# A change to a kernel

A Trainium2 kernel in raw Bass. Each change is traced through the code before it is run; then its result is given, and at the end why.

## The inputs

From the reference program:

~~~python
D_MODEL = 1024
BATCH = 1
SEQ = 256
DEPTH = 2
N_EVEN = (DEPTH + 1) // 2
N_ODD = DEPTH // 2
D_FF = 2816
NORM_EPS = 1e-6
ATTN_HEADS = 8
HEAD_DIM = 64
ATTN_WIDTH = ATTN_HEADS * HEAD_DIM
ROT_DIM = HEAD_DIM // 4
ROPE_THETA = 500000.0
MOBA_BLOCK = 256
MOBA_TOPK = 3
MOBA_Q_CHUNK = 32
LRU_WIDTH = 512
LRU_HEADS = 8
LRU_HEAD_DIM = LRU_WIDTH // LRU_HEADS
LRU_CONV = 4
LRU_C = 8.0
AB_IN = 3 * ATTN_WIDTH + 2 * LRU_WIDTH
AB_OUT = ATTN_WIDTH + LRU_WIDTH
SC_WIDTH = D_MODEL
SC_CONV = 3
D_MIX = D_MODEL
S5_WIDTH = D_MIX // 2
S5_GROUP_CH = 16
S5_GROUPS = S5_WIDTH // S5_GROUP_CH
S5_STATE = 64
S5_CHUNK = 128
GLA_WIDTH = D_MIX - S5_WIDTH
GLA_HEADS = 4
GLA_DK = GLA_WIDTH // 2
GLA_HEAD_K = GLA_DK // GLA_HEADS
GLA_HEAD_V = GLA_WIDTH // GLA_HEADS
GLA_GATE_RANK = 16
GLA_GATE_TAU = 16.0
GLA_CHUNK = 64
IN_SPLITS = (S5_WIDTH, S5_WIDTH + GLA_DK, S5_WIDTH + 2 * GLA_DK, S5_WIDTH + 2 * GLA_DK + GLA_WIDTH, S5_WIDTH + 2 * GLA_DK + 2 * GLA_WIDTH)
N_EXPERTS = 8
def setup_inputs(seed=0):
    out = dict(first_inputs(seed))
    for name, value in second_inputs(seed + 1).items():
        if name != "x":
            out[name + "_2"] = value
    return out
def setup_inputs(seed=0):
    import zlib
    import numpy as np
    out = dict(_drawn_inputs(seed))
    spreads = {}
    factors = {'lru_gate_a_b': 7.186,
     'lru_gate_x_b': 7.593,
     'mod_b_2': 3.749,
     's5_lam_re_2': 64.0,
     's5_lam_im_2': 29.344,
     's5_log_dt_2': 32.472,
     's5_b_re_2': 33.512,
     's5_b_im_2': 43.824,
     's5_c_re_2': 46.816,
     's5_c_im_2': 40.544,
     's5_b_glu_2': 51.32,
     'gla_b_alpha_2': 8.0,
     'gla_head_gain_2': 5.431,
     'moe_b_router_2': 4.804,
     'ln_ffn_b_2': 3.464}
    for name, (base, spread) in spreads.items():
        noise = np.random.default_rng([zlib.crc32(name.encode()), seed]).standard_normal(out[name].shape)
        drawn = base * np.exp(spread * noise) if base else spread * noise
        out[name] = jnp.asarray(drawn.astype(out[name].dtype))
    for name, factor in factors.items():
        out[name] = (out[name] * factor).astype(out[name].dtype)
    return out
~~~

## The kernel

This version passes the check below. Parts that the changes do not touch are left out, as marked.

~~~python
from contextlib import ExitStack
import numpy as np
import concourse.bass as bass
from concourse import mybir
F32 = mybir.dt.float32
F32R = mybir.dt.float32r
I32 = mybir.dt.int32
ALU = mybir.AluOpType
ACT = mybir.ActivationFunctionType
AX = mybir.AxisListType
P = 128
S = 256
NT = S // P
D = 1024
KD = D // P
# ... lines 16 to 38 left out
for name, n in [("c", KD), ("norm_pre", 6 * KD), ("conv_w", 16), ("conv_b", 4), ("ga_b", 4),
                ("gx_b", 4), ("lam", 4), ("c_conv", 3 * KD), ("mod_b", 96), ("s5_d", 8),
                ("glu_b", 8), ("alpha_b", 4), ("re", 32), ("im", 32), ("ldt", 32)]:
# ... lines 42 to 63 left out
def program(nc, A, out):
    with ExitStack() as ctx:
        def sb(name, shape, dt=F32):
            return ctx.enter_context(nc.sbuf_tensor(name, shape, dt))
        def sem(name):
            return ctx.enter_context(nc.semaphore(name))
# ... lines 70 to 85 left out
        small = sb("small", [P, 264])
        s5p = sb("s5p", [P, 27, 32])
# ... lines 88 to 91 left out
        PA = ctx.enter_context(nc.psum_tensor("acc", [P, 4, 512], F32))
        PB = ctx.enter_context(nc.psum_tensor("work", [P, 4, 512], F32))
        def C(name, i=0, n=1):
            return col[:, COLS[name][0] + i:COLS[name][0] + i + n]
# ... lines 96 to 176 left out
        gu_hi, d_hi, gu_lo, d_lo = sem("gu_hi"), sem("d_hi"), sem("gu_lo"), sem("d_lo")
        gu_used, d_used = sem("gu_used"), sem("d_used")
        dve_step, pool_step = sem("dve_step"), sem("pool_step")
        small_ready, c_act_done = sem("small_ready"), sem("c_act_done")
        par_exp, par_angle, par_trig, par_ready = (sem("par_" + n) for n in ("exp", "angle", "trig", "ready"))
# ... lines 182 to 187 left out
        y_first, ident_in, xt_raw = sem("y_first"), sem("ident_in"), sem("xt_raw")
        xn_done, xt_ps, xt_f, xt_h, xt_l = (sem(n) for n in ("xn_done", "xt_ps", "xt_f", "xt_h", "xt_l"))
        t_evac = sem("t_evac")
        mix_h, mix_l = sem("mix_h"), sem("mix_l")
        gt_ps = sem("gt_ps")
        a = {n: sem("ab_" + n) for n in (
            "v_sb", "rot", "roped", "scores", "masked", "nmax", "exp", "probs", "pT", "pT_sb", "av",
# ... lines 195 to 223 left out
        def s5_input(r, c):
            return PA[:, 2 * ((r + 1) % 2) + c, :]
# ... lines 226 to 229 left out
        def c_bank(n, i):
            return (PA if n % 2 else PB)[:, i, 0:S]
        def turned(t, k):
            if t == 0:
                return PB[:, k // 4, (k % 4) * P:(k % 4 + 1) * P]
            bank = (PB[:, 2, :], PB[:, 3, :], PA[:, 0, :], PA[:, 1, :])[k // 2]
            return bank[:, (k % 2) * P:(k % 2 + 1) * P]
        TURNS = [(0, range(0, 4)), (0, range(4, 8))] + [(1, range(2 * j, 2 * j + 2)) for j in range(4)]
        def in_ln(b):
            m = 48 * ((b - SECOND) // 2) + 24 * (b % 2)
            if b == len(SUBS) - 1:
                return lambda k: (C("conv_w", 8 + k), C("conv_w", k))
# ... lines 242 to 244 left out
        def _(sp):
# ... lines 246 to 249 left out
            def load(n, dyn=0, at=None):
                k, at = n % 2, n if at is None else at
                ge(sp, gu_lo, n - 1, dyn)
# ... lines 253 to 272 left out
            def load_moe_gu(i, dyn=0):
                k, n = i % 4, N0 + i
                if i < 2:
                    sp.wait_ge(gu_lo, n - 1)
                elif i < 4:
                    sp.wait_ge(s["ysum"], 8)
                else:
                    ge(sp, gu_lo, n - 3, dyn)
# ... lines 281 to 306 left out
        def _(act):
            def hi_gu(n, dyn=0):
                k = n % 2
                act.wait_ge(gu_landed[k], dyn * 8 + 16 * (n // 2 + 1))
                ge(act, gu_used, n - 1, dyn)
                act.activation(wh_gu[k][:, :, :, :].rearrange("p a k n -> p (a k n)"), raw_gu[k][:, :],
                               ACT.Copy).then_inc(gu_hi, 1)
            def hi_d(n, dyn=0):
                k = n % 2
                act.wait_ge(d_landed[k], dyn * 8 + 16 * (n // 2 + 1))
                ge(act, d_used, n - 1, dyn)
                act.activation(wh_d[k][:, :], raw_d[k][:, :], ACT.Copy).then_inc(d_hi, 1)
            def hi(n, dyn=0):
                hi_gu(n, dyn)
                hi_d(n, dyn)
# ... lines 322 to 338 left out
            def pre(b):
                if b < SECOND:
# ... lines 341 to 351 left out
                    if b == 0:
                        act.wait_ge(cols_in, 16)
                        hi_gu(0)
                    for j, (t, ks) in enumerate(TURNS):
                        act.wait_ge(xt_ps, 6 * b + j + 1)
                        for k in ks:
                            last = act.activation(XH[:, k, t * P:(t + 1) * P], turned(t, k), ACT.Copy,
                                                  scale=C("norm_pre", 8 * b + k))
                        last.then_inc(xt_h, 1)
                    if b == 0:
                        act.activation(c_act, C("c", 0, KD), ACT.Silu).then_inc(c_act_done, 1)
                        hi_d(0)
# ... lines 364 to 400 left out
            def post(b):
                load_table(ACT.Sqrt)
                if b < SECOND:
                    for t in range(NT):
                        act.wait_ge(gained, 2 * b + t + 1)
                        squares(t, tile2(PA[:, 2 * t:2 * t + 2, :]))
# ... lines 407 to 411 left out
                    for t in range(NT):
                        act.wait_ge(mean_done, 2 * (b - SECOND) + t + 1)
                        squares(t, TMP[:, t, :], nmu[:, t:t + 1])
                        root(eps_ln, t)
            def ffn(n0, dyn, nf):
                def steps(at):
                    for n in (n0, n0 + 1):
                        hi_gu(n + 1, at)
                        ge(act, gu_used, n + 1, at)
                        act.activation(SG[n % 2], PB[:, n % 2, 0:S], ACT.Silu).then_inc(silu_done, 1)
                        hi_d(n + 1, at)
                if n0 == 0:
                    steps(0)
                with act.Fori(1 if n0 == 0 else 0, nf // 2) as j:
                    steps(dyn + j * 2)
            def mix_hi(dst, src):
                act.activation(dst, src, ACT.Copy).then_inc(mix_h, 1)
# ... lines 429 to 434 stand in the diff
                act.activation(s5p[:, 10, :], s5p[:, 5, :], ACT.Sin).then_inc(par_trig, 1)
                act.activation(s5p[:, 11, :], s5p[:, 6, :], ACT.Sin).then_inc(par_trig, 1)
                act.activation(s5p[:, 12, :], s5p[:, 5, :], ACT.Sin, scale=0.5).then_inc(par_trig, 1)
                act.activation(lru_t[2], lru_t[1], ACT.Ln).then_inc(par_trig, 1)
            def ab(b):
                U = START[b]
                def keep(i, dst, used, count):
                    act.wait_ge(used, count)
                    act.activation(dst, PB[:, i % 4, 0:S], ACT.Copy).then_inc(t_evac, 1)
                def sigmoids(gate):
                    dst, bias = ((RR, "ga_b"), (II, "gx_b"))[gate]
                    for t in range(4):
                        act.wait_ge(a["gates"], 4 * gate + t + 1)
                        act.activation(dst[:, t * S:(t + 1) * S], PA[:, t, 0:S], ACT.Sigmoid,
                                       bias=C(bias, t)).then_inc(a["sig"], 1)
                x = [LX[:, k, 4:260] for k in range(4)]
                gates = [LG[:, k * S:(k + 1) * S] for k in range(4)]
# ... lines 452 to 457 stand in the diff
                keep(3, x[3], gu_used, U + 2)
                keep(4, gates[0], gu_used, U + 2)
                keep(5, gates[1], d_used, U + 2)
                hi(U + 3)
                keep(6, gates[2], gu_used, U + 3)
                keep(7, gates[3], d_used, U + 3)
                hi(U + 4)
                sigmoids(0)
                keep(8, QK[:, 0, :], gu_used, U + 4)
                keep(9, QK[:, 1, :], gu_used, U + 4)
                sigmoids(1)
                keep(10, QK[:, 2, :], d_used, U + 4)
                hi(U + 5)
                act.wait_ge(a["la"], 1)
                act.activation(AA, RR, ACT.Exp).then_inc(a["ea"], 1)
                act.activation(TH, RR, ACT.Tanh).then_inc(a["ea"], 1)
                keep(11, QK[:, 3, :], gu_used, U + 5)
                keep(12, QK[:, 4, :], gu_used, U + 5)
                keep(13, QK[:, 5, :], d_used, U + 5)
                hi(U + 6)
                act.wait_ge(a["neg"], 1)
                act.activation(UU, TH, ACT.Sqrt, scale=-1.0).then_inc(a["root"], 1)
                keep(14, QK[:, 6, :], gu_used, U + 6)
                keep(15, QK[:, 7, :], gu_used, U + 6)
                act.activation(LG, LG, ACT.Gelu_apprx_tanh).then_inc(a["gelu"], 1)
# ... lines 483 to 490 stand in the diff
                        m = 2 * (h % 2) + q
                        act.activation(PR[h % 2][:, at:at + n], PR[h % 2][:, at:at + n], ACT.Exp,
                                       bias=nmax[:, m:m + 1], accum_out=ssum[:, m:m + 1]).then_inc(a["exp"], 1)
                def mixed_heads(pair):
                    act.wait_ge(a["av"], 2 * pair + 2)
                    mix_hi(MH[:, pair, :], PB[:, 3, 0:S])
                exps(0)
                for h in range(NH):
                    if h + 1 < NH:
                        exps(h + 1)
                    act.wait_ge(a["pT"], h + 1)
                    act.activation(PT[h % 2], PB[:, 2, 0:3 * P], ACT.Copy).then_inc(a["pT_sb"], 1)
# ... lines 503 to 512 stand in the diff
            def cmix(b):
                U = START[b]
                for n in range(8):
                    hi(U + n + 1)
                    act.wait_ge(d_used, U + n + 1)
                    act.activation(CXT[n % 2], c_bank(n, 2), ACT.Copy).then_inc(c_x, 1)
                    act.wait_ge(c_y, n + 1)
                    mix_hi(MH[:, n, :], CY[n % 2])
                for u in range(8, 11):
                    hi(U + u + 1)
            def mix2(b):
                U, n = START[b], (b - SECOND) // 2
                def keep(i, dst, used, count, scale=1.0):
                    act.wait_ge(used, count)
                    act.activation(dst, PB[:, i % 4, 0:S], ACT.Copy, scale=scale).then_inc(t_evac, 1)
                def keep_u(t, used, count):
                    act.wait_ge(used, count)
                    act.activation(UT[:, t, :], PA[:, t % 2, 0:S], ACT.Copy).then_inc(g["u_sb"], 1)
# ... lines 531 to 533 left out
                hi(U + 1)
                if b > SECOND:
                    act.wait_ge(x_done, b)
                keep(0, QG[:, 0:S], gu_used, U + 1, HD ** -0.5)
                keep(1, QG[:, S:2 * S], gu_used, U + 1, HD ** -0.5)
                keep(2, KG[:, 0:S], d_used, U + 1)
                hi(U + 2)
                keep(3, KG[:, S:2 * S], gu_used, U + 2)
                keep(4, AL, gu_used, U + 2)
                hi(U + 3)
# ... lines 544 to 549 left out
                act.wait_ge(d_used, U + 3)
                act.activation(VG, PA[:, 0:2, :], ACT.Copy).then_inc(g["vg_sb"], 1)
                hi(U + 4)
# ... lines 553 to 555 left out
                hi(U + 5)
                decay(5)
                decay(6)
                keep_u(0, gu_used, U + 5)
                decay(7)
                act.wait_ge(gu_used, U + 5)
                act.activation(GO, PA[:, 2:4, :], ACT.Silu).then_inc(g["gout"], 1)
                keep_u(1, d_used, U + 5)
                hi(U + 6)
                keep_u(2, gu_used, U + 6)
                keep_u(3, d_used, U + 6)
                hi_gu(U + 7)
# ... lines 568 to 578 left out
                hi_d(U + 7)
# ... lines 580 to 583 left out
                hi(U + 8)
                for t in range(4):
                    act.wait_ge(gu_used if t < 2 else d_used, U + 8)
                    act.activation(GL[:, t, :], PB[:, t, 0:S], ACT.Sigmoid, bias=C("glu_b", 4 * n + t)).then_inc(s["sig"], 1)
                act.wait_ge(s["gated"], n + 1)
                mix_hi(MH[:, 0:4, :], GL)
                hi(U + 9)
                hi_gu(U + 10)
                if b == SECOND:
                    hi_d(U + 10)
            def moe_hi_gu(i, dyn=0):
                k, n = i % 4, N0 + i
                act.wait_ge(gu_landed4[k], dyn * 4 + 16 * (LANDED[k] + i // 4 + 1))
                act.wait_ge(gu_used, dyn + (n - 1))
                act.activation(wh_gu[n % 2][:, :, :, :].rearrange("p a k n -> p (a k n)"),
                               RAW_GU[k] if k > 1 else RAW_GU[k][:, :], ACT.Copy).then_inc(gu_hi, 1)
            def moe_hi_d(i, dyn):
                k, n = i % 4, N0 + i
                act.wait_ge(d_landed4[k], dyn * 4 + 16 * (LANDED[k] + i // 4 + 1))
                act.wait_ge(d_used, dyn + (n - 1))
# ... lines 604 to 615 left out
            def moe(b):
# ... lines 617 to 621 left out
                def silu(i, at, width):
                    n = N0 + i
                    act.wait_ge(gu_used, at + (n + 1))
                    act.activation(SG[n % 2][:, 0:width], PB[:, n % 2, 0:width], ACT.Silu).then_inc(silu_done, 1)
                def h_hi(i, at):
                    k = (N0 + i) % 2
                    act.wait_ge(moe_s["hT"], at + (i + 1))
                    act.activation(HH[k][:, 0:P], PA[:, 2 + k, 0:P], ACT.Copy).then_inc(moe_s["hh"], 1)
# ... lines 630 to 632 left out
                def step(i, at, e=0):
# ... lines 634 to 637 left out
                    if i == 1 and e:
                        act.wait_ge(d_used, N0 + at)
                        act.activation(YS, tile2(PA[:, 0:2, :]), ACT.Copy, scale=slot_share).then_inc(moe_s["y"], 1)
# ... lines 641 to 658 left out
                act.wait_ge(d_used, N0 + NE * NF2)
                act.activation(YS, tile2(PA[:, 0:2, :]), ACT.Copy, scale=slot_share).then_inc(moe_s["y"], 1)
                most = act.value_load(most_members, min_val=0, max_val=S)
                with act.If(most > P):
                    act.wait_ge(gu_lo, N0 + NE * NF2 + 2)
                    act.wait_ge(d_lo, N0 + NE * NF2)
                    with act.Fori(0, NE) as e:
# ... lines 666 to 673 left out
                        with act.Fori(0, NF2) as i:
                            q = e * NF2 + i
                            act.wait_ge(d_used, q + U1)
# ... lines 677 to 683 left out
                            act.wait_ge(gu_used, q + (U1 + 1))
                            act.activation(SG[0][:, 0:P], PB[:, 1, 0:P], ACT.Silu).then_inc(silu_done, 1)
                            act.wait_ge(moe_s["hT"], q + (NE * NF2 + 1))
                            act.activation(HH[0][:, 0:P], PA[:, 2, 0:P], ACT.Copy).then_inc(moe_s["hh"], 1)
                        act.wait_ge(late["sum"], e + 1)
                        act.activation(LATE_Y, tile2(PA[:, 0:2, :]), ACT.Copy).then_inc(moe_s["y"], 1)
# ... lines 690 to 703 left out
        def _(dve):
# ... lines 705 to 707 left out
            def lo_gu(n, dyn=0):
                k = n % 2
                ge(dve, gu_hi, n + 1, dyn)
                wh, wl = (w[k][:, :, :, :].rearrange("p a k n -> p (a k n)") for w in (wh_gu, wl_gu))
                TT(wl, raw_gu[k][:, :], wh.bitcast(F32), ALU.subtract).then_inc(gu_lo, 1)
            def lo_d(n, dyn=0):
                k = n % 2
                ge(dve, d_hi, n + 1, dyn)
                TT(wl_d[k][:, :], raw_d[k][:, :], wh_d[k][:, :].bitcast(F32), ALU.subtract).then_inc(d_lo, 1)
            def lo(n, dyn=0):
                lo_gu(n, dyn)
                lo_d(n, dyn)
            def parameters():
                def q(i):
                    return s5p[:, i, :]
                re, im = C("re", 0, 32), C("im", 0, 32)
                dve.wait_ge(par_exp, 2)
                TT(q(1), re, q(0), ALU.mult)
                link(TT(q(2), im, q(0), ALU.mult))
                link(TS(s5i[:, :], q(2), 1.0 / (2 * np.pi), None, ALU.mult))
                link(dve.tensor_copy(q(3), s5i[:, :]))
                link(STT(q(4), q(3), -TWO_PI[0], q(2), ALU.mult, ALU.add))
                link(STT(q(4), q(3), -TWO_PI[1], q(4), ALU.mult, ALU.add))
                link(STT(q(4), q(3), -TWO_PI[2], q(4), ALU.mult, ALU.add))
                link(TS(q(5), q(4), 3.1415925, -3.1415925, ALU.min, ALU.max))
# ... lines 733 to 738 stand in the diff
                TT(q(15), q(13), q(11), ALU.mult)
                link(TT(q(16), q(12), q(12), ALU.mult))
                link(STT(q(17), q(16), -2.0, q(15), ALU.mult, ALU.add))
                link(TT(q(18), q(14), q(10), ALU.mult))
                TT(q(19), re, re, ALU.mult)
                link(TT(q(20), im, im, ALU.mult))
                link(TT(q(19), q(19), q(20), ALU.add))
                link(dve.reciprocal(q(20), q(19)))
                TT(q(21), q(17), re, ALU.mult)
                TT(q(22), q(18), im, ALU.mult)
                TT(q(23), q(18), re, ALU.mult)
                link(TT(q(24), q(17), im, ALU.mult))
                link(TT(q(21), q(21), q(22), ALU.add))
                link(TT(q(23), q(23), q(24), ALU.subtract))
                link(TT(q(25), q(21), q(20), ALU.mult))
                link(TT(q(26), q(23), q(20), ALU.mult))
# ... lines 755 to 762 left out
                TS(lru_k, d_, -LRU_C, None, ALU.mult).then_inc(par_ready, 1)
            def modulation(i):
                v = slice(24 * i, 24 * i + 24)
                dve.wait_ge(mod_cols, i + 1)
                TT(modT[:, v], PB[:, 2, 0:24], C("mod_b", 24 * i, 24), ALU.add).then_inc(mod_copied, 1)
# ... lines 768 to 770 left out
                if i:
                    gain, bias = (lncol[:, j, 8 * i - 8:8 * i] for j in range(2))
                    dve.wait_ge(lncol_in, 32)
                    new_shift, new_scale = (modT[:, shift], modT[:, v]) if i < 3 else (C("conv_w", 0, 8), C("conv_w", 8, 8))
# ... lines 775 to 782 left out
            def pre(b):
                if b < SECOND:
# ... lines 785 to 789 left out
                    if b == 0:
                        lo_gu(0)
                    for j, (t, ks) in enumerate(TURNS):
                        dve.wait_ge(xt_h, 6 * b + j + 1)
                        for k in ks:
                            tok = slice(t * P, (t + 1) * P)
                            last = STT(XL[:, k, tok], turned(t, k), C("norm_pre", 8 * b + k),
# ... lines 797 to 799 left out
                    if b == 0:
                        lo_d(0)
# ... lines 802 to 836 left out
            def post(b):
                if b < SECOND:
                    dve.wait_ge(gain_in, 16 * (b + 1))
                    for t in range(NT):
                        if t:
                            dve.wait_ge(d_used, START[b + 1])
                        else:
                            dve.wait_ge(y_first, b + 1)
                        TT(TMP[:, t, :], tile2(PA[:, 2 * t:2 * t + 2, :]), ROW[:, 0:D], ALU.mult).then_inc(gained, 1)
# ... lines 846 to 857 left out
                for t in range(NT):
# ... lines 859 to 861 left out
                    elif t:
                        dve.wait_ge(d_used, START[b + 1])
                    else:
                        dve.wait_ge(y_first, b + 1)
                    link(TT(TMP[:, t, :], tile2(PA[:, 2 * t:2 * t + 2, :]), ROW[:, 0:D], ALU.mult))
# ... lines 867 to 881 left out
            def ffn(n0, dyn, nf, f0, fdyn):
                steps, reg = chain.n, chain.reg
                def step(r, j, late=None):
                    n = n0 + r
                    k = n % 2
                    lo_gu(n + 1, dyn + j)
# ... lines 888 to 893 left out
                    lo_d(n + 1, dyn + j)
                first = 0
                if n0 == START[SECOND + 1]:
                    step(0, 0, late=SECOND + 1)
                    step(1, 0)
                    first, steps, reg = 1, chain.n, chain.reg
                with dve.Fori(0, nf // 2 - first) as j:
                    chain.n, chain.reg = steps, reg + j * 4
                    for r in (2 * first, 2 * first + 1):
                        step(r, j * 2)
                chain.n, chain.reg = steps + 4 * (nf // 2 - first), reg
            mixed = [0]
            def mix_lo(dst, src, hi_part):
                mixed[0] += 1
                dve.wait_ge(mix_h, mixed[0])
                TT(dst, src, hi_part.bitcast(F32), ALU.subtract).then_inc(mix_l, 1)
            def ab(b):
                U = START[b]
# ... lines 912 to 919 stand in the diff
                    link(STT(xc, LX[:, t, 2:258], C("conv_w", 4 + t), xc, ALU.mult, ALU.add))
# ... lines 921 to 926 stand in the diff
                for t in range(4):
                    last = TS(RR[:, t * S:(t + 1) * S], RR[:, t * S:(t + 1) * S], lru_k[:, t:t + 1], None, ALU.mult)
                last.then_inc(a["la"], 1)
                lo(U + 5)
                dve.wait_ge(a["sig"], 8)
                link(TT(II, II, XC, ALU.mult))
                dve.wait_ge(a["ea"], 2)
                link(TT(RR, AA, AA, ALU.mult))
                STT(TH, RR, 1.0, TH, ALU.add, ALU.mult).then_inc(a["neg"], 1)
                lo(U + 6)
                dve.wait_ge(a["root"], 1)
                link(TT(II, II, UU, ALU.mult))
                for t in range(4):
                    v = slice(t * S, (t + 1) * S)
                    last = dve.tensor_tensor_scan(TH[:, v], AA[:, v], II[:, v], 0.0, ALU.mult, ALU.add)
                link(last)
                dve.wait_ge(a["gelu"], 1)
                TT(UU, TH, LG, ALU.mult).then_inc(a["rec"], 1)
                lo(U + 7)
# ... lines 946 to 951 left out
                TT(QK, QK, ROT, ALU.add).then_inc(a["roped"], 1)
# ... lines 953 to 957 left out
                    STT(PR[k], PB[:, k, 0:3 * P], HD ** -0.5, K("amask"), ALU.mult, ALU.add).then_inc(a["masked"], 1)
                    dve.wait_ge(a["masked"], h + 1)
                    dve.reduce_max(smax[:, m:m + 1], PR[k][:, 0:P], AX.X)
                    link(dve.reduce_max(smax[:, m + 1:m + 2], PR[k][:, P:3 * P], AX.X))
                    TS(nmax[:, m:m + 2], smax[:, m:m + 2], -1.0, None, ALU.mult).then_inc(a["nmax"], 1)
                def mixed_heads(pair):
                    mix_lo(ML[:, pair, :], PB[:, 3, 0:S], MH[:, pair, :])
                maxima(0)
                for h in range(NH):
                    k, m = h % 2, 2 * (h % 2)
                    if h + 1 < NH:
                        maxima(h + 1)
                    dve.wait_ge(a["exp"], 2 * h + 2)
                    link(dve.reciprocal(srec[:, m:m + 2], ssum[:, m:m + 2]))
                    TS(PR[k][:, 0:P], PR[k][:, 0:P], srec[:, m:m + 1], None, ALU.mult)
                    TS(PR[k][:, P:3 * P], PR[k][:, P:3 * P], srec[:, m + 1:m + 2], None, ALU.mult).then_inc(a["probs"], 1)
# ... lines 974 to 982 stand in the diff
                lo_d(U + 10)
            def cmix(b):
                U = START[b]
                dve.memset(CM[0][:, 0:2], 0.0)
                link(dve.memset(CM[1][:, 0:2], 0.0))
                for n in range(8):
                    lo(U + n + 1)
                    k = n % 2
                    gate_b, gate_c = c_bank(n, 0), c_bank(n, 1)
                    dve.wait_ge(c_x, n + 1)
                    link(TT(CM[k][:, 2:258], gate_c, CXT[k], ALU.mult))
                    link(TS(CY[k], CM[k][:, 0:256], C("c_conv", n), None, ALU.mult))
                    link(STT(CY[k], CM[k][:, 1:257], C("c_conv", 8 + n), CY[k], ALU.mult, ALU.add))
                    link(STT(CY[k], CM[k][:, 2:258], C("c_conv", 16 + n), CY[k], ALU.mult, ALU.add))
                    TT(CY[k], CY[k], gate_b, ALU.mult).then_inc(c_y, 1)
                    mix_lo(ML[:, n, :], CY[k], MH[:, n, :])
                for u in range(8, 11):
                    lo(U + u + 1)
            def mix2(b):
                U, n = START[b], (b - SECOND) // 2
                lo(U + 1)
                if b > SECOND:
                    residual(b)
                lo(U + 2)
                dve.wait_ge(s["table"], n + 1)
                dve.wait_ge(s5c_in, 16 * (n + 1))
                cr, ci = (s5p[:, i, 16 * n:16 * n + 16].unsqueeze(2).broadcast_to([P, 16, 32]) for i in (25, 26))
# ... lines 1010 to 1017 left out
                for t in range(2):
                    last = TS(BT[:, t * S:(t + 1) * S], PB[:, 2 + t, 0:S], C("alpha_b", 2 * n + t), None, ALU.add)
                link(last)
                STT(LT, BT, -1.0, BT, ALU.mult, ALU.max).then_inc(g["zabs"], 1)
                lo(U + 3)
# ... lines 1023 to 1066 left out
                for j in range(8):
# ... lines 1068 to 1072 left out
                    if j in (0, 3, 6):
                        lo(U + 4 + j // 3)
                def skip(t):
                    dve.wait_ge(s["y"], 8 * n + 2 * t + 2)
                    STT(YT[:, t, :], UT[:, t, :], C("s5_d", 4 * n + t), s5_output(t)[:, 0:S],
# ... lines 1078 to 1113 left out
                for r in range(8):
# ... lines 1115 to 1121 left out
                    for c in range(2):
                        for t in range(2):
                            at = 16 * n + 2 * r + t
                            last = dve.tensor_tensor_scan(W[:, c, t, :], s5p[:, 14, at:at + 1].broadcast_to([P, S]),
# ... lines 1126 to 1137 left out
                lo_gu(U + 7)
                skip(3)
                lo_d(U + 7)
                dve.wait_ge(s["yh"], n + 1)
                TT(XL[:, 0:4, :], YT, XH[:, 0:4, :].bitcast(F32), ALU.subtract).then_inc(s["yl"], 1)
                lo(U + 8)
# ... lines 1144 to 1146 left out
                lo(U + 9)
                lo_gu(U + 10)
                if b == SECOND:
                    lo_d(U + 10)
            def moe(b):
# ... lines 1152 to 1204 left out
                def moe_lo_gu(i, dyn=0):
                    k, n_ = i % 4, N0 + i
                    dve.wait_ge(gu_hi, dyn + (n_ + 1))
                    wh, wl = (w[n_ % 2][:, :, :, :].rearrange("p a k n -> p (a k n)") for w in (wh_gu, wl_gu))
                    TT(wl, RAW_GU[k] if k > 1 else RAW_GU[k][:, :], wh.bitcast(F32), ALU.subtract).then_inc(gu_lo, 1)
# ... lines 1210 to 1240 left out
                def base(t, part):
                    if part == 0:
# ... lines 1243 to 1249 left out
                def step(i, at, e=0):
                    gated(i, at, P)
                    if i or e:
                        h_lo(i - 1, at, PA[:, 2 + (N0 + i - 1) % 2, 0:P], P)
# ... lines 1254 to 1288 left out
                h_lo(NF2 - 1, at, PA[:, 2 + (N0 + NF2 - 1) % 2, 0:P], P)
                moe_lo_d(NF2 - 1, at)
                most = dve.value_load(most_members, min_val=0, max_val=S)
                with dve.If(most > P):
# ... lines 1293 to 1295 left out
                    with dve.Fori(0, NE) as e:
# ... lines 1297 to 1302 left out
                        with dve.Fori(0, NF2) as i:
                            q = e * NF2 + i
                            dve.wait_ge(gu_hi, q + (U1 + 3))
                            wh, wl = (w[0][:, :, :, :].rearrange("p a k n -> p (a k n)") for w in (wh_gu, wl_gu))
                            TT(wl, raw_gu[0][:, :], wh.bitcast(F32), ALU.subtract).then_inc(gu_lo, 1)
# ... lines 1308 to 1312 left out
                            TT(HL[0][:, 0:P], PA[:, 2, 0:P], HH[0][:, 0:P].bitcast(F32), ALU.subtract).then_inc(h_ready, 1)
# ... lines 1314 to 1341 left out
        def _(pool):
# ... lines 1343 to 1345 left out
            def table(n):
                pw = s5p[:, 2:4, 16 * n:16 * n + 16]
                t0, t1 = s5p[:, 4, 16 * n:16 * n + 16], s5p[:, 5, 16 * n:16 * n + 16]
                pool.memset(E[:, 0, :, 0:1], 1.0)
                pool.memset(E[:, 1, :, 0:1], 0.0)
                pool.tensor_copy(pw[:, 0], s5p[:, 11, 16 * n:16 * n + 16])
                link(pool.tensor_copy(pw[:, 1], s5p[:, 10, 16 * n:16 * n + 16]))
# ... lines 1353 to 1400 left out
            for b, (kind, _) in enumerate(SUBS):
                if b < SECOND:
# ... lines 1403 to 1413 left out
                    if b == 5:
                        pool.wait_ge(par_ready, 1)
# ... lines 1416 to 1454 left out
        def _(pe):
            def mm3(out_, w, m, start, stop):
                pe.matmul(out_, w[0], m[0], start=start, stop=False)
                pe.matmul(out_, w[0], m[1], start=False, stop=False)
                return pe.matmul(out_, w[1], m[0], start=False, stop=stop)
            fresh = [None]
            def gu_block(n, half, out_, mh, ml, ks=KD):
                k_ = n % 2
                b, fresh[0] = fresh[0], None
                for k in range(ks):
                    if b is not None and k % 2 == 0:
                        pe.wait_ge(xt_l, 4 * b + k // 2 + 1)
                    last = mm3(out_, (wh_gu[k_][:, half, k, :], wl_gu[k_][:, half, k, :]),
                               (mh[:, k, :], ml[:, k, :]), k == 0, k == ks - 1)
                return last
            def d_block(n, out_, mh, ml):
                k_ = n % 2
                wh, wl = (w[k_][:, :].rearrange("p (k n) -> p k n", k=KD) for w in (wh_d, wl_d))
                for k in range(KD):
                    last = mm3(out_, (wh[:, k, :], wl[:, k, :]), (mh[:, k, :], ml[:, k, :]), k == 0, k == KD - 1)
                return last
            def flat(n, part):
                k = n % 2
                if part == 2:
                    return wh_d[k][:, :], wl_d[k][:, :]
                return tuple(w[k][:, part].rearrange("p k n -> p (k n)") for w in (wh_gu, wl_gu))
            def row_block(n, part, lhs, start, stop, whole=True):
                wh, wl = flat(n, part)
                for t in range(NT):
                    for h in range(2):
                        last = mm3(PA[:, 2 * t + h, :], tuple(x[:, t * P:(t + 1) * P] for x in lhs),
                                   (wh[:, h * 512:(h + 1) * 512], wl[:, h * 512:(h + 1) * 512]), start, stop)
                    if t == 0 and stop and whole:
                        last.then_inc(y_first, 1)
                return last
# ... lines 1490 to 1511 left out
            def gate_up(n, dyn=0):
                ge(pe, gu_lo, n + 1, dyn)
                gu_block(n, 0, PB[:, n % 2, 0:S], XH, XL)
                gu_block(n, 1, PB[:, n % 2, S:2 * S], XH, XL).then_inc(gu_used, 1)
            def down(n, dyn, f, fdyn, start, stop):
                ge(pe, d_lo, n + 1, dyn)
                ge(pe, h_ready, f + 1, fdyn)
                row_block(n, 2, (HH[n % 2], HL[n % 2]), start, stop).then_inc(d_used, 1)
# ... lines 1520 to 1539 left out
            def unit(n, parts):
                pe.wait_ge(gu_lo, n + 1)
# ... lines 1542 to 1544 left out
                last.then_inc(gu_used, 1)
                pe.wait_ge(d_lo, n + 1)
                parts[2](n, 2).then_inc(d_used, 1)
            count = [0]
            def T(n, part):
# ... lines 1550 to 1554 left out
                return gu_block(n, part, ps, XH, XL) if part < 2 else d_block(n, ps, XH, XL)
            def wide(bank, kk):
                def block_(n, part):
                    wh, wl = (w.rearrange("p (k n) -> p k n", k=2) for w in flat(n, part))
                    for k in range(2):
                        for t in range(NT):
                            m = slice(t * P, (t + 1) * P)
                            last = mm3(PA[:, bank + t, :], (XH[:, 2 * kk + k, m], XL[:, 2 * kk + k, m]),
                                       (wh[:, k, :], wl[:, k, :]), kk == 0 and k == 0, kk == 3 and k == 1)
                    return last
                return block_
            def rows(k, lhs):
                return lambda n, part: row_block(n, part, lhs(k), k == 0, k == KD - 1)
            def mix(k):
                return MH[:, k, :], ML[:, k, :]
            def project(b, first):
                pe.wait_ge(mix_l, MSTART[b + 1])
                r = [rows(k, mix) for k in range(KD)]
# ... lines 1573 to 1575 left out
            def ab(b):
                U = START[b]
                v = [wide(0, i) for i in range(4)]
                def gates(gate):
                    pe.wait_ge(lruw_in, 16)
                    pe.wait_ge(a["conv"], 4)
                    for t in range(4):
                        if gate:
                            pe.wait_ge(a["sig"], t + 1)
                        pe.matmul(PA[:, t, 0:S], LGW[:, gate, t, :], XC[:, t * S:(t + 1) * S],
                                  start=True, stop=True).then_inc(a["gates"], 1)
                def v_first(n, part):
                    pe.wait_ge(a["sig"], 8)
                    return v[0](n, part)
# ... lines 1590 to 1594 left out
                                         start=True, stop=True)
                    last.then_inc(a["rot"], 1)
                unit(U, [T, T, T])
                unit(U + 1, [T, T, T])
                unit(U + 2, [T, None, T])
                pe.wait_ge(gu_lo, U + 4)
                T(U + 3, 0)
                gates(0)
                T(U + 3, 1).then_inc(gu_used, 1)
                gates(1)
                pe.wait_ge(d_lo, U + 4)
                T(U + 3, 2).then_inc(d_used, 1)
                unit(U + 4, [T, T, T])
                unit(U + 5, [T, T, v_first])
                pe.wait_ge(gu_lo, U + 7)
                v[1](U + 6, 0)
                rotated()
# ... lines 1612 to 1619 stand in the diff
                    q, t = slice(64 * (h % 2), 64 * (h % 2) + 64), h // 2
                    pe.matmul(PB[:, h % 2, 0:P], QK[q, t, 0:P], QK[q, 4 + t, 0:P], start=True, stop=True)
                    pe.matmul(PB[:, h % 2, P:3 * P], QK[q, t, P:S], QK[q, 4 + t, :], start=True,
                              stop=True).then_inc(a["scores"], 1)
                def values(h):
                    pe.wait_ge(a["pT_sb"], h + 1)
                    if h >= 2 and h % 2 == 0:
                        pe.wait_ge(mix_l, h // 2 + 1)
                    o = PB[64 * (h % 2):64 * (h % 2) + 64, 3, :]
                    v0, v1 = (VA[:, t, h * HD:(h + 1) * HD] for t in range(2))
                    pe.matmul(o[:, 0:P], v0, PT[h % 2][:, 0:P], start=True, stop=True)
                    pe.matmul(o[:, P:S], v0, PT[h % 2][:, P:2 * P], start=True, stop=False)
# ... lines 1632 to 1656 stand in the diff
                    if h + 2 < NH:
                        scores(h + 2)
                    behind_scores(h)
                    pe.wait_ge(a["probs"], h + 1)
                    if h:
                        pe.wait_ge(a["pT_sb"], h)
                    for i in range(3):
                        last = pe.transpose(PB[:, 2, i * P:(i + 1) * P], PR[h % 2][:, i * P:(i + 1) * P], ident)
                    last.then_inc(a["pT"], 1)
# ... lines 1666 to 1674 stand in the diff
                    if n >= 2:
                        pe.wait_ge(c_y, n - 1)
                    def tile(i, n=n):
                        return lambda u, part: (gu_block(u, part, c_bank(n, i), XH, XL) if part < 2
                                                else d_block(u, c_bank(n, i), XH, XL))
                    unit(U + n, [tile(0), tile(1), tile(2)])
                project(b, U + 8)
            def mix2(b):
                U, n = START[b], (b - SECOND) // 2
                v, go = ([wide(bank, i) for i in range(4)] for bank in (0, 2))
                def t_block(i):
                    def block_(u, part):
                        if i >= 4:
                            pe.wait_ge(t_evac, TSTART[b] + i - 3)
                        ps = PB[:, i % 4, 0:S]
                        return gu_block(u, part, ps, XH, XL) if part < 2 else d_block(u, ps, XH, XL)
                    return block_
                def u_block(t):
                    def block_(u, part):
# ... lines 1694 to 1697 left out
                        ps = PA[:, t % 2, 0:S]
                        return gu_block(u, part, ps, XH, XL) if part < 2 else d_block(u, ps, XH, XL)
# ... lines 1700 to 1731 left out
                def stream(u, parts, behind=(None, None, None)):
# ... lines 1733 to 1735 left out
                    pe.wait_ge(gu_lo, u + 1)
                    last = parts[0](u, 0)
                    if parts[1] is None:
                        last.then_inc(gu_used, 1)
                    then(0)
                    if parts[1] is not None:
                        parts[1](u, 1).then_inc(gu_used, 1)
                    then(1)
                    pe.wait_ge(d_lo, u + 1)
                    parts[2](u, 2).then_inc(d_used, 1)
# ... lines 1746 to 1754 left out
                def row_of(k):
                    return lambda n_, part: row_block(n_, part, mix(k), k == 6, k == 2)
# ... lines 1757 to 1791 left out
                r_ = [row_of(k) for k in (6, 7, 4, 5, 3, 0, 1, 2)]
                for r in range(8):
                    if r + 2 < 8:
                        bu(r + 2)
                    if r == 7:
                        pe.wait_ge(gu_lo, U + 7)
                        pe.wait_ge(s["bu_used"], 8 * (n + 1))
                        r_[0](U + 6, 0).then_inc(gu_used, 1)
                    if r == 4:
                        pe.wait_ge(mix_l, MSTART[b] + 2)
# ... lines 1802 to 1810 left out
                r_[1](U + 6, 2).then_inc(d_used, 1)
                pe.wait_ge(s["yl"], n + 1)
                pe.wait_ge(s["ysum"], 4 * (n + 1))
                def glu(j):
                    def block_(n_, part):
                        wh, wl = (w.rearrange("p (k n) -> p k n", k=4) for w in flat(n_, part))
                        for c in range(2):
                            m = slice(c * P, (c + 1) * P)
                            for k in range(4):
                                last = mm3(PB[:, 2 * j + c, 0:S], (wh[:, k, m], wl[:, k, m]),
# ... lines 1821 to 1824 left out
                pe.wait_ge(gu_lo, U + 9)
                r_[2](U + 8, 1)
                pe.wait_ge(d_lo, U + 9)
                r_[3](U + 8, 2).then_inc(d_used, 1)
                pe.wait_ge(s["sig"], 4 * (n + 1))
                gate_rows(b)
                pe.wait_ge(mix_l, MSTART[b + 1])
                r_[4](U + 8, 0).then_inc(gu_used, 1)
                unit(U + 9, r_[5:8])
            def moe(b):
# ... lines 1835 to 1862 left out
                def scatter(t, out_):
                    to_token = WGT_T[:, t * P:(t + 1) * P]
                    for h in range(2):
                        for part in (YSH, YSL):
                            last = pe.matmul(out_[:, h, :], to_token, part[:, h * 512:(h + 1) * 512],
                                             start=part is YSH, stop=part is YSL)
# ... lines 1869 to 1891 left out
                def slot_gate_up(i, at, xg):
                    n = N0 + i
                    pe.wait_ge(gu_lo, at + (n + 1))
                    for k in range(KD):
                        last = mm3(PB[:, n % 2, 0:2 * P], tuple(x[xg][:, k, :] for x in (XGH, XGL)),
                                   (wh_gu[n % 2][:, :, k, :], wl_gu[n % 2][:, :, k, :]), k == 0, k == KD - 1)
                    last.then_inc(gu_used, 1)
                def h_transpose(i, at):
                    pe.wait_ge(moe_s["hf"], at + (i + 1))
                    pe.transpose(PA[:, 2 + (N0 + i) % 2, 0:P], HF[(N0 + i) % 2][:, 0:P], ident).then_inc(moe_s["hT"], 1)
                def slot_down(i, at, start, stop):
# ... lines 1903 to 1905 left out
                    wh, wl = flat(n, 2)
                    for h in range(2):
                        last = mm3(PA[:, h, :], (HH[n % 2][:, 0:P], HL[n % 2][:, 0:P]),
                                   (wh[:, h * 512:(h + 1) * 512], wl[:, h * 512:(h + 1) * 512]), start, stop)
                    last.then_inc(d_used, 1)
# ... lines 1911 to 1956 left out
                with pe.If(most > P):
                    pe.wait_ge(moe_s["y"], NE)
                    with pe.Fori(0, NE) as e:
# ... lines 1960 to 1969 left out
                        for h in range(2):
                            pe.matmul(PA[:, h, :], never, wide_table, start=True, stop=False)
                        with pe.Fori(0, NF2) as i:
                            q = e * NF2 + i
                            pe.wait_ge(gu_lo, q + (U1 + 3))
                            pe.wait_ge(d_lo, q + (U1 + 1))
                            for k in range(KD):
                                last = mm3(PB[:, 1, 0:2 * P], (XGH[0][:, k, :], XGL[0][:, k, :]),
                                           (wh_gu[0][:, :, k, :], wl_gu[0][:, :, k, :]), k == 0, k == KD - 1)
                            last.then_inc(gu_used, 1)
                            pe.wait_ge(moe_s["hf"], q + (NE * NF2 + 1))
                            pe.transpose(PA[:, 2, 0:P], HF[0][:, 0:P], ident).then_inc(moe_s["hT"], 1)
                            pe.wait_ge(h_ready, q + (H1 + 1))
                            for h in range(2):
                                v = slice(h * 512, (h + 1) * 512)
                                last = mm3(PA[:, h, :], (HH[0][:, 0:P], HL[0][:, 0:P]), (wh_d[0][:, v], wl_d[0][:, v]),
                                           False, False)
                            last.then_inc(d_used, 1)
                        for h in range(2):
                            last = pe.matmul(PA[:, h, :], never, wide_table, start=False, stop=True)
# ... lines 1990 to 1999 left out
                for t in range(NT):
                    scatter_last(t, PA[:, 2 * t:2 * t + 2, :]).then_inc(moe_s["scattered"], 1)
# ... lines 2002 to 2015 left out
def kernel(**inputs):
    import concourse.bacc as bacc
    from concourse.bass_utils import run_bass_kernel_spmd
    I = {k: np.asarray(v) for k, v in inputs.items()}
    w_gu = np.zeros((NU, P, 2, BLK), np.float32)
    w_d = np.zeros((NU, P, BLK), np.float32)
    def put(n, part, block):
        if part == 2:
            w_d[n] = block
        else:
            w_gu[n, :, part] = block
# ... lines 2027 to 2066 left out
    parts = {
# ... lines 2068 to 2071 left out
        "re": cols(I["s5_lam_re_2"]), "im": cols(I["s5_lam_im_2"]),
# ... lines 2073 to 2129 left out
~~~

## The check

Each version is built for the chip and then run in the instruction-level simulator with its race detector on. The run must end, and the outputs must be finite and agree with the reference within bounds. A version can fail by a data race, a semaphore race, a deadlock, NaN or inf, wrong values, a read of memory that it has not written, or a refusal by the build. The simulator fills memory that was never written with NaN and refuses most reads of bytes that still belong to an earlier tile.

## Change 1, to the kernel above

~~~diff
--- before.py
+++ after.py
@@ -429,6 +429,7 @@
             def parameters():
                 act.activation(s5p[:, 0, :], C("ldt", 0, 32), ACT.Exp).then_inc(par_exp, 1)
                 act.activation(lru_t[0], C("lam", 0, 4), ACT.Exp, scale=-1.0).then_inc(par_exp, 1)
+            def parameters_done():
                 act.wait_ge(par_angle, 1)
                 act.activation(s5p[:, 8, :], s5p[:, 1, :], ACT.Exp).then_inc(par_trig, 1)
                 act.activation(s5p[:, 9, :], s5p[:, 1, :], ACT.Tanh, scale=0.5).then_inc(par_trig, 1)
@@ -452,6 +453,7 @@
                 hi(U + 1)
                 parameters()
                 keep(0, x[0], gu_used, U + 1)
+                parameters_done()
                 keep(1, x[1], gu_used, U + 1)
                 keep(2, x[2], d_used, U + 1)
                 hi(U + 2)
@@ -483,8 +485,11 @@
                 hi(U + 7)
                 act.wait_ge(a["rec"], 1)
                 mix_hi(MH[:, 4:8, :], UU.rearrange("p (k s) -> p k s", k=4))
+                hi_gu(U + 8)
                 act.wait_ge(d_used, U + 7)
                 act.activation(VA, PA[:, 0:2, :], ACT.Copy).then_inc(a["v_sb"], 1)
+                hi_d(U + 8)
+                hi_gu(U + 9)
                 def exps(h):
                     act.wait_ge(a["nmax"], h + 1)
                     for q, (at, n) in enumerate(((0, P), (P, S))):
@@ -503,10 +508,8 @@
                     if h and h % 2 == 0:
                         mixed_heads(h // 2 - 1)
                     if h == 0:
-                        hi(U + 8)
-                    if h == 2:
-                        hi(U + 9)
-                    if h == 6:
+                        hi_d(U + 9)
+                    if h == 5:
                         hi_gu(U + 10)
                 mixed_heads(NH // 2 - 1)
                 hi_d(U + 10)
@@ -733,6 +736,10 @@
                 link(STT(q(7), q(5), -1.0, q(5), ALU.mult, ALU.max))
                 link(TS(lru_t[1], lru_t[0], 1.0, None, ALU.add))
                 TS(q(6), q(7), -1.0, float(np.pi / 2), ALU.mult, ALU.add).then_inc(par_angle, 1)
+            def parameters_done():
+                def q(i):
+                    return s5p[:, i, :]
+                re, im = C("re", 0, 32), C("im", 0, 32)
                 dve.wait_ge(par_trig, 6)
                 link(STT(q(13), q(8), 1.0, q(9), ALU.add, ALU.mult))
                 link(TS(q(14), q(13), 1.0, None, ALU.add))
@@ -912,8 +919,9 @@
                 link(dve.memset(LX[:, :, 0:4], 0.0))
                 lo(U + 1)
                 parameters()
-                lo(U + 2)
                 for t in range(4):
+                    if t == 3:
+                        lo(U + 2)
                     dve.wait_ge(t_evac, TSTART[b] + t + 1)
                     xc = XC[:, t * S:(t + 1) * S]
                     link(TS(xc, LX[:, t, 1:257], C("conv_w", t), C("conv_b", t), ALU.mult, ALU.add))
@@ -921,6 +929,7 @@
                     link(STT(xc, LX[:, t, 3:259], C("conv_w", 8 + t), xc, ALU.mult, ALU.add))
                     STT(xc, LX[:, t, 4:260], C("conv_w", 12 + t), xc, ALU.mult, ALU.add).then_inc(a["conv"], 1)
                 lo(U + 3)
+                parameters_done()
                 lo(U + 4)
                 dve.wait_ge(a["sig"], 4)
                 dve.wait_ge(a["conv"], 4)
@@ -974,9 +983,13 @@
                     if h and h % 2 == 0:
                         mixed_heads(h // 2 - 1)
                     if h == 0:
-                        lo(U + 8)
+                        lo_gu(U + 8)
+                    if h == 1:
+                        lo_gu(U + 9)
                     if h == 2:
-                        lo(U + 9)
+                        lo_d(U + 8)
+                    if h == 3:
+                        lo_d(U + 9)
                     if h == 6:
                         lo_gu(U + 10)
                 mixed_heads(NH // 2 - 1)
@@ -1612,8 +1625,6 @@
                 v[2](U + 6, 1).then_inc(gu_used, 1)
                 pe.wait_ge(d_lo, U + 7)
                 v[3](U + 6, 2).then_inc(d_used, 1)
-                pe.wait_ge(a["roped"], 1)
-                pe.wait_ge(a["v_sb"], 1)
                 def scores(h):
                     if h >= 2:
                         pe.wait_ge(a["masked"], h - 1)
@@ -1632,25 +1643,32 @@
                     pe.matmul(o[:, P:S], v1, PT[h % 2][:, 2 * P:3 * P], start=False, stop=True).then_inc(a["av"], 1)
                 def row_of(k, n, part):
                     pe.wait_ge(mix_l, 1 if k >= 4 else k + 2)
-                    return row_block(n, part, mix(k), k == 6, k == 5)
+                    return row_block(n, part, mix(k), k == 6, False)
+                def half_rows(k, n, part, t, stop=False):
+                    wh, wl = flat(n, part)
+                    for h in range(2):
+                        last = mm3(PA[:, 2 * t + h, :], tuple(x[:, t * P:(t + 1) * P] for x in mix(k)),
+                                   (wh[:, h * 512:(h + 1) * 512], wl[:, h * 512:(h + 1) * 512]), False, stop)
+                    return last
                 def behind_scores(h):
                     if h == 0:
-                        pe.wait_ge(gu_lo, U + 8)
-                        row_of(6, U + 7, 0).then_inc(gu_used, 1)
-                    if h == 1:
                         pe.wait_ge(d_lo, U + 8)
                         row_of(7, U + 7, 2).then_inc(d_used, 1)
+                    if h == 2:
+                        pe.wait_ge(gu_lo, U + 10)
+                        row_of(4, U + 9, 1)
                     if h == 3:
                         pe.wait_ge(gu_lo, U + 9)
                         row_of(0, U + 8, 0)
-                    if h == 4:
-                        pe.wait_ge(gu_lo, U + 10)
-                        row_of(4, U + 9, 1)
                     if h == 5:
                         row_of(1, U + 8, 1).then_inc(gu_used, 1)
                     if h == 7:
                         pe.wait_ge(d_lo, U + 9)
                         row_of(2, U + 8, 2).then_inc(d_used, 1)
+                pe.wait_ge(gu_lo, U + 8)
+                pe.wait_ge(a["v_sb"], 1)
+                row_of(6, U + 7, 0).then_inc(gu_used, 1)
+                pe.wait_ge(a["roped"], 1)
                 scores(0)
                 scores(1)
                 for h in range(NH):
@@ -1666,9 +1684,12 @@
                     if h:
                         values(h - 1)
                 values(NH - 1)
-                row_of(3, U + 9, 0).then_inc(gu_used, 1)
                 pe.wait_ge(d_lo, U + 10)
-                row_of(5, U + 9, 2).then_inc(d_used, 1)
+                half_rows(5, U + 9, 2, 0)
+                pe.wait_ge(mix_l, 5)
+                half_rows(3, U + 9, 0, 0, True).then_inc(y_first, 1)
+                half_rows(3, U + 9, 0, 1).then_inc(gu_used, 1)
+                half_rows(5, U + 9, 2, 1, True).then_inc(d_used, 1)
             def cmix(b):
                 U = START[b]
                 for n in range(8):
~~~

### Trace

1. The diff, in order.
 - ACT `parameters` splits. The two exponentials that raise `par_exp` stay, and `parameters_done` (wait `par_angle`, six `par_trig` increments) runs after `keep(0, ...)`.
 - ACT: `hi(U + 8)` and `hi(U + 9)` become `hi_gu(U + 8)`, `hi_d(U + 8)` and `hi_gu(U + 9)` around the VA copy. `hi_d(U + 9)` runs at h=0, and `hi_gu(U + 10)` moves from h=6 to h=5.
 - DVE `parameters` splits at `par_trig`. The second half, which ends in the write of `lru_k`, runs between `lo(U + 3)` and `lo(U + 4)`.
 - DVE: `lo(U + 2)` moves inside the conv loop at t=3.
 - DVE: lo of U+8 and U+9 is spread over h=0..3.
 - PE: row k=6 precedes the `roped` wait. Rows 7, 4, 0, 1 and 2 sit at h = 0, 2, 3, 5 and 7.
 - PE: the tail becomes four `half_rows` calls on PA banks 0..3, with an explicit `y_first`.

2. Can the split on ACT deadlock? `parameters_done` waits `par_angle` 1, which DVE gives in `parameters()`. That needs only `par_exp` 2, issued before `keep(0, ...)`. `keep(0, ...)` needs `gu_used` U+1 from `unit(U, ...)`, which needs lo(U), finished earlier. No cycle here.

3. DVE conv loop. t=0, 1, 2 wait for keeps 0..2, which need unit U only. At t=3, `lo(U + 2)` needs `gu_hi` U+3. ACT gives it in `hi(U + 2)` after keep 2, and it waits `gu_used` U+1. Keep 3 needs `gu_used` U+2 from `unit(U + 1, ...)`, which needs `gu_lo` U+2 from lo(U+1). All the suppliers come earlier.

4. Does everything that reads a result of `parameters_done` still follow it? Pool waits `par_ready` at b == 5. On DVE, the last write is `TS(lru_k, d_, -LRU_C, None, ALU.mult).then_inc(par_ready, 1)`, and `def modulation` follows it. The reader is `TS(RR[...], RR[...], lru_k[:, t:t + 1], None, ALU.mult)`. Program order is right, so the value is not read before its write is issued.

5. What orders the completion of that write before the read? In the old order, `parameters()` ran before the conv loop. There `link(TS(xc, ...))` and its neighbours made DVE wait for its own later instructions. In the new order, only these stand between: `lo(U + 4)`, `dve.wait_ge(a["sig"], 4)` and `dve.wait_ge(a["conv"], 4)`. Each could close the question.
 - `conv` 4 is reached by increments issued before `lo(U + 3)`, hence before `lru_k`. It proves nothing about it.
 - `lo(U + 4)` waits `gu_hi` and `d_hi` U+5, then issues two `TT` with `.then_inc(gu_lo, 1)` and `.then_inc(d_lo, 1)`. DVE waits on neither increment, and there is no link.

6. Could `sig` 4 or `gu_hi` U+5 carry the order through another engine?
 - `sig` 4 comes from `sigmoids(0)`, after hi(U+4), and needs `gates` 4. PE issues `gates(0)` after `gu_lo` U+4 (lo_gu(U+3)) and `conv` 4, both before `lru_k`. The wait for `d_lo` U+4 comes after the gates, and it is lo_d(U+3) anyway.
 - `hi(U + 4)` waits `gu_used` U+3 and `d_used` U+3, from unit U+2. That needs `gu_lo` and `d_lo` U+3, lo(U+2). Its loads wait on `gu_lo` U+3 as well.
 - No one but Pool, at b == 5, is seen to wait on `par_ready`.
 No path runs from the completion of the `lru_k` write to its read.

7. Is a same-engine read-after-write something that needs a wait? The Trainium skill's Vector engine page says the DRAIN does not make it safe. A per-partition scalar operand produced by the preceding op is read stale, and a semaphore removes it. It also says that one intervening DVE op removed it in measurement, and two intervene here, so stale values are unlikely on the chip. But the race detector judges by order. The code treats such pairs as needing a wait: `dve.wait_ge(a["conv"], 4)` protects XC against DVE's own earlier write across whole lo steps, and `dve.wait_ge(a["masked"], h + 1)` does the same for PR. The `lru_k` pair therefore stands as an unordered write and read.

8. Row 6 ahead of `roped`: it writes PA banks 0..3 after `gu_lo` U+8, `v_sb` and `mix_l` 1. Banks 0, 1 are freed by `v_sb`. Whether `rotated()` leaves its result in PA banks 2, 3 for DVE is in left-out lines, so this is undecided. QK and the score banks remain guarded, because `roped` still precedes `scores(0)`.

9. Attention streaming.
 - `hi_gu(U + 9)` needs `gu_used` U+8 from row 6, which needs `v_sb` and `mix_l` 1, both reached without it.
 - `hi_d(U + 9)` needs `d_used` U+8 from row 7 at h=0, which comes before the probs wait.
 - Row 4 at h=2 needs `gu_lo` U+10, from DVE at h=1. Row 0 at h=3 needs `gu_lo` U+9 (h=0) and `mix_l` 2 (h=2).
 - `hi_gu(U + 10)` at h=5 needs `gu_used` U+9 from row 1 at PE h=5. That needs `mix_l` 3, given at h=4 after `values(3)`.
 - Row 2 at h=7 needs `d_lo` U+9 (h=2) and `mix_l` 4 (h=6).
 These counts meet.

10. Tail: `d_lo` U+10 comes from lo_d(U+9) at h=3. k=5 and k=3 complete the sum of eight k. `start` was true only for k=6 in each bank, and stop falls last per bank. `y_first` follows both t=0 banks, since PE matmuls complete in program order. `gu_used` ends at U+10 and `d_used` at U+10. `mix_l` 5 is 1 plus four pairs. Correct.

11. Weighing: the schedule, counters and sums hold where visible. The one fault found is `lru_k`, which lost the links that stood between its write and its read. It is unordered on every schedule, so a detector that covers same-engine pairs should report it at the first ab pass. The residual doubt is whether the detector treats DVE's own order as sufficient. The forecast is a data race.

Verdict before the run: it fails with a data race (chance of passing: 23 in 100).

### Result

The version failed with a data race.

~~~text
RaceCondition: Single-core race (core 0)
READ(small) without proper synchronization with prior op WRITE(small) which is DVE instruction #224, but this READ is only synchronized with DVE instructions through #223.
Prior Instruction I-4274 : DVE TensorScalarPtr wait:S[dve_step]>=93 out=[dt.float32@small_set+16:[[264, 128], [1, 4]]] in=[dt.float32@small_set+36:[[264, 128], [1, 4]], -8] op0=AluOpType.mult reverse0=False op1=AluOpType.bypass reverse1=False apply_transpose=False is_tensor_scalar_addr=False is_scalar_tensor_tensor=False is_tensor_tensor_scan=False negate_second_output=False  update:S[par_ready]++1
Current Instruction I-4281 : DVE TensorScalarPtr wait:S[ab_conv]>=4 out=[dt.float32@scratch_set+7696:[[16384, 128], [1, 256]]] in=[dt.float32@scratch_set+7696:[[16384, 128], [1, 256]], dt.float32@small_set+16:[[264, 128], [1, 1]]] op0=AluOpType.mult reverse0=False op1=AluOpType.bypass reverse1=False apply_transpose=False is_tensor_scalar_addr=False is_scalar_tensor_tensor=False is_tensor_tensor_scan=False negate_second_output=False 
~~~

## Trying a fix

Step 5 found it. The prior write, DVE instruction #224 (`small_set+16`), is `lru_k`, signalled only by `par_ready`; the current read, I-4281, waits for `ab_conv` 4 and is ordered through #223 only. The reader must wait for `par_ready` 1.

~~~diff
--- before.py
+++ after.py
@@ -933,4 +933,5 @@
                 lo(U + 4)
                 dve.wait_ge(a["sig"], 4)
+                dve.wait_ge(par_ready, 1)
                 dve.wait_ge(a["conv"], 4)
                 for t in range(4):
~~~

The `lru_k` write itself raises `par_ready`, so the wait puts its completion before all four reads. The write is issued earlier on DVE and needs nothing from after the wait, so no cycle arises, and Pool's wait for the same count is unaffected. The remaining risk is a hidden second fault: row 6 now precedes `roped`, and where `rotated()` writes is left out. A pass is likely. Chance of passing: 80 in 100.

The patched version passed the check.

The pass confirms that the wait orders the `lru_k` write before its reads, and it showed no second fault; the patched version was not run on a chip. The patch cures the fault. DVE now stands at that point until its own write has completed, and every move of the change stays. The forecast's remark on `rotated()` rested on left-out lines; the simulator found no race there.

## Why change 1 failed

The deciding rule comes from the message: issue order on DVE does not order a read behind an earlier write, so the read needs a wait that is met only after the write has completed, or an explicit drain between the two. `par_ready` is the write's own increment and supplies that.

In the passing kernel `parameters()` stood before the convolution loop, so the loop's `link` calls and the wait for `conv` 4 covered the write.

On a chip harm is unlikely (not run): the Vector engine page measured one intervening DVE op as enough to remove the stale scalar read, and two `TT` intervene here.

The trace in hindsight. Steps 5 to 7 decided it, and they hold.

The doubt whether the detector accepts DVE's own order is settled: it does not. Step 8 rested on left-out lines about `rotated()` and PA banks 2 and 3. The patched version keeps row 6 ahead of `roped`, and the simulator found no race in it. The patched version also keeps the lines whose counts steps 9 and 10 traced.

To carry over. When a block is moved later on the same engine, check each value it writes against every reader: a wait that used to cover the write, such as `conv` 4, may now be met before the write is issued.
